# A change to a kernel

A Trainium2 kernel in Tile for eight cores. Each change is traced through the code before it is run; then its result is given, and at the end why.

## The inputs

From the reference program:

~~~python
D_MODEL = 2048
BATCH = 1
SEQ = 256
DEPTH = 1
MEM_LEN = 256
BRANCH_W = D_MODEL // 2
N_BRANCH = 4
MOBA_HEADS = 8
MOBA_HEAD_DIM = BRANCH_W // MOBA_HEADS
MOBA_BLOCK = 256
MOBA_TOPK = 3
MOBA_Q_CHUNK = 16
CONV_WIDTH = 3
DSA_HEADS = 8
DSA_HEAD_DIM = BRANCH_W // DSA_HEADS
IDX_HEADS = 4
IDX_DIM = 64
DSA_TOPK_MAX = 256
DSA_Q_CHUNK = 64
MEM_HEADS = 4
MEM_HEAD_DIM = BRANCH_W // MEM_HEADS
EPS = 1e-6
SPLIT_SIZES = (BRANCH_W,) * 14 + (IDX_HEADS * IDX_DIM, IDX_DIM, IDX_HEADS) + (D_MODEL,) * N_BRANCH
IN_COLS = 14 * BRANCH_W + IDX_HEADS * IDX_DIM + IDX_DIM + IDX_HEADS + N_BRANCH * D_MODEL
kernel_name = 'hybrid_moba_conv_dsa_memory_gated'
_drawn_inputs = setup_float32
def setup_float32(seed: int = 0) -> dict:
    key = jax.random.key(0)
    ks = jax.random.split(key, 11)
    f32 = jnp.float32
    x = jax.random.normal(ks[0], (BATCH, SEQ, D_MODEL), f32)
    mem = jax.random.normal(ks[1], (BATCH, MEM_LEN, D_MODEL), f32)
    ln_g = 1.0 + 0.02 * jax.random.normal(ks[2], (DEPTH, D_MODEL), f32)
    w_in = jax.random.normal(ks[3], (DEPTH, D_MODEL, IN_COLS), f32) * D_MODEL ** -0.5
    conv_w = jax.random.normal(ks[4], (DEPTH, CONV_WIDTH, BRANCH_W), f32) * CONV_WIDTH ** -0.5
    conv_b = 0.02 * jax.random.normal(ks[5], (DEPTH, BRANCH_W), f32)
    mem_ln_g = 1.0 + 0.02 * jax.random.normal(ks[6], (DEPTH, D_MODEL), f32)
    w_mem_kv = jax.random.normal(ks[7], (DEPTH, D_MODEL, 2 * BRANCH_W), f32) * D_MODEL ** -0.5
    w_branch = jax.random.normal(ks[8], (DEPTH, N_BRANCH, BRANCH_W, D_MODEL), f32) * BRANCH_W ** -0.5
    w_out = jax.random.normal(ks[9], (DEPTH, D_MODEL, D_MODEL), f32) * D_MODEL ** -0.5
    final_g = 1.0 + 0.02 * jax.random.normal(ks[10], (D_MODEL,), f32)
    return {'x': x, 'mem': mem, 'ln_g': ln_g, 'w_in': w_in, 'conv_w': conv_w, 'conv_b': conv_b,
            'mem_ln_g': mem_ln_g, 'w_mem_kv': w_mem_kv, 'w_branch': w_branch, 'w_out': w_out,
            'final_g': final_g}
def setup_float32(seed=0):
    import zlib
    import numpy as np
    out = dict(_drawn_inputs(seed))
    spreads = {}
    factors = {'ln_g': 3.618, 'conv_b': 34.32, 'mem_ln_g': 24.45, 'final_g': 8.206}
    for name, (base, spread) in spreads.items():
        noise = np.random.default_rng([zlib.crc32(name.encode()), seed]).standard_normal(out[name].shape)
        drawn = base * np.exp(spread * noise) if base else spread * noise
        out[name] = __import__('jax').numpy.asarray(drawn.astype(out[name].dtype))
    for name, factor in factors.items():
        out[name] = (out[name] * factor).astype(out[name].dtype)
    return out
def setup_inputs():
    return {k: jnp.asarray(v).astype(jnp.bfloat16) for k, v in setup_float32(0).items()}
~~~

## The kernel

This version passes the check below.

~~~python
import numpy as np
from concourse import mybir, bass
BF = mybir.dt.bfloat16
F32 = mybir.dt.float32
F16 = mybir.dt.float16
ALU = mybir.AluOpType
ACT = mybir.ActivationFunctionType
AX = mybir.AxisListType
BIG = 1.0e30
GONE = -3.0e38
EPS = 1e-6
BW = 1024
IDX0 = 14 * BW
GATE0 = IDX0 + 256 + 64 + 4
ISL = 82
U16 = mybir.dt.uint16
WARM = 5
def input_shard_spec():
    cols = ("core_a", "core_b", "hbm")
    return {
        "w_branch": (None, None, None, cols),
        "w_out": (None, None, cols),
    }
def kernel(tc, ins, outs):
    nc = tc.nc
    win = ins["w_in"][0].rearrange("(k p) c -> p k c", p=128)
    wmem = ins["w_mem_kv"][0].rearrange("(k p) c -> p k c", p=128)
    wbr = ins["w_branch"][0]
    wout = ins["w_out"][0].rearrange("(k p) c -> p k c", p=128)
    xv = ins["x"][0].rearrange("(t p) c -> p t c", p=128)
    mv_ = ins["mem"][0].rearrange("(t p) c -> p t c", p=128)
    ov = outs[0][0].rearrange("(t p) c -> p t c", p=128)
    V, S, G, T, D = nc.vector, nc.scalar, nc.gpsimd, nc.tensor, nc.sync
    tab = np.zeros((8, 128, 4), np.float32)
    for c in range(8):
        tab[c, :, 0] = 0.0 if c < 4 else -BIG
        tab[c, :, 1] = 0.0 if c < 4 else 1.0
        tab[c, :, 2] = 1.0 if c < 4 else 0.0
    flags_d = nc.inline_tensor(tab, name="core_flags")
    pid = D.partition_id()
    lo = pid % 4
    attn_col = D.snap((pid // 4) * (8 * BW) + lo * 256)
    gate_col = D.snap(pid * 256)
    with (
        tc.sbuf_pool(name="cst", bufs=1) as cst,
        tc.sbuf_pool(name="wp", bufs=10) as wp,
        tc.sbuf_pool(name="wk", bufs=2) as wk,
        tc.psum_pool(name="pt", bufs=2) as pt,
        tc.psum_pool(name="pa", bufs=4) as pa,
        tc.psum_pool(name="pm", bufs=2) as pm,
    ):
        every1 = cst.tile([128, 8, 2, 256], BF, name="every1")
        every2 = cst.tile([128, 8, 2, 256], BF, name="every2")
        parts = cst.tile([128, 8, ISL], F16, name="parts")
        isum = cst.tile([128, 8, ISL], F32, name="isum")
        every3 = [[cst.tile([128, 8, 128], BF, name=f"every3_{t}{c}") for c in range(2)] for t in range(2)]
        every4 = [cst.tile([128, 8, 258], U16, name=f"every4_{t}") for t in range(2)]
        shared = [every1, every2, parts, isum, *every3[0], *every3[1], *every4]
        with tc.collective(replica_groups=[list(range(8))], shared_outs=[a[:] for a in shared], sems=10) as cc:
            order = {mybir.EngineType.PE, mybir.EngineType.DVE, mybir.EngineType.Activation, mybir.EngineType.Pool}
            sched = tc.manual_schedule(engines=order)
            sched.__enter__()
            def send(i, dst, src, **pat):
                inc = cc.remote_dma_broadcast_einops(dst[:], src, remote_sem=cc.sems[i], **pat)
                cc.wait_inc(cc.sems[i], inc, acquire=[dst[:]])
            warm = cst.tile([128, 512], BF, name="warm")
            V.memset(warm[:], 0.0)
            identf = cst.tile([128, 128], F32, name="identf")
            G.memset(identf[:], 0.0)
            G.affine_select(out=identf[:], in_=identf[:], compare_op=ALU.not_equal, fill=1.0,
                            base=0, pattern=[[-1, 128]], channel_multiplier=1)
            wps = pm.tile([128, 512], F32, name="wps", tag="pm")
            for _ in range(WARM):
                T.matmul(wps[:], lhsT=warm[:, 0:128], rhs=warm[:], start=True, stop=True)
            identb = cst.tile([128, 128], BF, name="identb")
            identh = cst.tile([128, 128], F16, name="identh")
            ident2 = cst.tile([128, 128], BF, name="ident2")
            ones = cst.tile([128, 128], F32, name="ones")
            pw = cst.tile([128, 2], F32, name="pw")
            V.memset(ones[:], 1.0)
            V.memset(pw[:], -0.5)
            V.tensor_copy(identb[:], identf[:])
            V.tensor_copy(identh[:], identf[:])
            V.tensor_scalar(out=ident2[:], in0=identf[:], scalar1=2.0, scalar2=None, op0=ALU.mult)
            caus = []
            for t, w in ((0, 128), (1, 256)):
                c = cst.tile([128, w], F32, name=f"caus{t}")
                G.memset(c[:], 0.0)
                G.affine_select(out=c[:], in_=c[:], compare_op=ALU.is_ge, fill=-BIG,
                                base=128 * t, pattern=[[-1, w]], channel_multiplier=1)
                caus.append(c)
            u = cst.tile([128, 2, 258], F32, name="u")
            V.memset(u[:, :, 0:2], 0.0)
            ip = cst.tile([128, 2, ISL * 4], F16, name="ip")
            V.memset(ip[:, :, 324:ISL * 4], 0.0)
            vecx = cst.tile([16, 128], BF, name="vecx")
            vec = cst.tile([10, 128], BF, name="vec")
            vecz = cst.tile([16, 128], BF, name="vecz")
            xs = cst.tile([128, 2, 2048], BF, name="xs", tag="xsres")
            zs = cst.tile([128, 2, 2048], BF, name="zs", tag="zsg")
            S.dma_start(out=vecx[:], in_=ins["ln_g"][0].rearrange("(k p) -> k p", p=128))
            for i in range(4):
                D.dma_start(out=xs[:, :, i * 512:(i + 1) * 512], in_=xv[:, :, i * 512:(i + 1) * 512])
            fl = cst.tile([128, 4], F32, name="fl")
            def load_w(w, src, c, halves=4):
                n = 16 // halves
                for h in range(halves):
                    D.dma_start(out=w[:, h * n:(h + 1) * n, :], in_=src[:, h * n:(h + 1) * n, bass.ds(c, 256)])
            def wtile(name):
                return wp.tile([128, 16, 256], BF, name=name, tag="w")
            wq, wkk, wv, wg = [wtile(n) for n in ("wq", "wkk", "wv", "wg")]
            load_w(wq, win, attn_col)
            spid = S.partition_id()
            slo = spid % 4
            S.dma_start(out=vec[0:2, :], in_=ins["ln_g"][0][bass.ds(spid * 256, 256)].rearrange("(k p) -> k p", p=128))
            S.dma_start(out=vec[2:8, :],
                        in_=ins["conv_w"][0][:, bass.ds(slo * 256, 256)].rearrange("j (i p) -> j i p", p=128))
            S.dma_start(out=vec[8:10, :], in_=ins["conv_b"][0][bass.ds(slo * 256, 256)].rearrange("(i p) -> i p", p=128))
            xr = cst.tile([128, 2, 256], BF, name="xr")
            D.dma_start(out=xr[:], in_=xv[:, :, bass.ds(gate_col, 256)])
            iw = cst.tile([128, 2, 324], BF, name="iw")
            D.dma_start(out=iw[:], in_=win[:, bass.ds(pid * 2, 2), IDX0:IDX0 + 324])
            for j, w in enumerate((wkk, wv, wg)):
                load_w(w, win, attn_col + (j + 1) * BW, 4 if j == 0 else 8)
                if j == 0:
                    D.dma_start(out=fl[:], in_=flags_d[bass.ds(pid, 1), :, :].rearrange("o p c -> p (o c)"))
            w0, w1, w2, w3 = [wtile(n) for n in ("w0", "w1", "w2", "w3")]
            def arm(rows, gvec, s2, c0, c1, c2, c3):
                D.dma_start(out=vecz[:], in_=gvec.rearrange("(k p) -> k p", p=128))
                for t in range(2):
                    for h in range(2):
                        D.dma_start(out=zs[:, t, h * 1024:(h + 1) * 1024], in_=rows[:, t, h * 1024:(h + 1) * 1024])
                load_w(w0, win, c0)
                load_w(w1, win, c1)
                load_w(w2, s2, c2)
                load_w(w3, s2, c3)
            with tc.If(pid < 4) as cmp:
                arm(mv_, ins["mem_ln_g"][0], wmem, lo * 256 + 12 * BW, lo * 256 + 13 * BW, lo * 256, lo * 256 + BW)
            with cmp.Else():
                arm(xv, ins["ln_g"][0], win, lo * 256 + 4 * BW, lo * 256 + 7 * BW, lo * 256 + 5 * BW, lo * 256 + 6 * BW)
            BORD = (1, 3, 0, 2)
            wr = {}
            for b in BORD:
                wr[b] = wtile("wr")
                load_w(wr[b], win, gate_col + (GATE0 + 2048 * b))
            wbt = {}
            for pair in ((1, 3), (0, 2)):
                w = wtile("wbp")
                for i, b in enumerate(pair):
                    wbt[b] = w[:, 8 * i:8 * i + 8, :]
                    for h in range(2):
                        D.dma_start(out=wbt[b][:, 4 * h:4 * h + 4, :],
                                    in_=wbr[b].rearrange("(k p) c -> p k c", p=128)[:, 4 * h:4 * h + 4, :])
            fg = cst.tile([128, 256], BF, name="fg")
            D.dma_start(out=fg[:], in_=ins["final_g"][bass.ds(gate_col, 256)].partition_broadcast(128))
            wo = wtile("wo")
            for h in range(4):
                D.dma_start(out=wo[:, 4 * h:4 * h + 4, :], in_=wout[:, 4 * h:4 * h + 4, :])
            def vec_cols(src, n, name):
                p = pm.tile([128, 16], BF, name="vps", tag="pm")
                T.transpose(p[:, 0:n], src[:], identb[0:n, 0:n])
                o = cst.tile([128, n], F32, name=name)
                V.tensor_copy(o[:], p[:, 0:n])
                return o
            def sq_act(src, dst):
                junk = wk.tile([128, 1024], BF, name="junk", bufs=1)
                S.activation(out=junk[:], in_=src, func=ACT.Square, accum_out=dst)
            def sq_dve(src, dst):
                junk = wk.tile([128, 1024], BF, name="junk2", tag="th")
                V.scalar_tensor_tensor(out=junk[:], in0=src, scalar=1.0, in1=src, op0=ALU.mult, op1=ALU.mult, accum_out=dst)
            def rstd_of(st):
                n = st.shape[1]
                r = cst.tile([128, 2, n], F32, name="r" + st.tensor.name[:6])
                V.tensor_reduce(out=r[:, 0, :], in_=st, axis=AX.X, op=ALU.add)
                V.tensor_scalar(out=r[:, 0, :], in0=r[:, 0, :], scalar1=1.0 / 2048, scalar2=EPS, op0=ALU.mult, op1=ALU.add)
                G.tensor_tensor(out=r[:, 1, :], in0=r[:, 0, :], in1=pw[:, 0:n], op=ALU.pow)
                return r[:, 1, :]
            def half_T(ps, w, zT, i, ks=range(16)):
                for k in ks:
                    T.matmul(ps, lhsT=w[:, k, i * 128:(i + 1) * 128], rhs=zT[:, k, :], start=(k == 0), stop=(k == 15))
            def acc():
                return pa.tile([128, 2, 256], F32, name="acc", tag="acc")
            def proj_T(w, zT):
                ps = acc()
                for i in range(2):
                    half_T(ps[:, i, :], w, zT, i)
                return ps
            def evac(ps, name, eng):
                o = cst.tile([128, 2, 256], F16, name=name)
                (S.copy if eng is S else V.tensor_copy)(o[:], ps[:])
                return o
            def silu2(ps, name):
                th = wk.tile([128, 2, 256], F32, name="th")
                S.activation(out=th[:], in_=ps[:], func=ACT.Tanh, scale=0.5)
                r = cst.tile([128, 2, 256], F32, name=name)
                V.scalar_tensor_tensor(out=r[:], in0=th[:], scalar=1.0, in1=ps[:], op0=ALU.add, op1=ALU.mult)
                return r
            xT0 = cst.tile([128, 16, 256], F16, name="xT0", tag="xT0")
            qps = [pa.tile([128, 256], F32, name="qacc", tag="acc") for _ in range(2)]
            def q_part(q):
                for i in range(2):
                    half_T(qps[i][:], wq, xT0, i, range(4 * q, 4 * q + 4))
            for q in range(4):
                ps = pt.tile([128, 4, 256], BF, name="xps", tag="pt")
                for kk in range(4):
                    for t in range(2):
                        T.transpose(ps[:, kk, t * 128:(t + 1) * 128], xs[:, t, (4 * q + kk) * 128:(4 * q + kk + 1) * 128], identb[:])
                if q == 0:
                    gx = vec_cols(vecx, 16, "gx")
                for kk in range(4):
                    k = 4 * q + kk
                    if kk < 2:
                        V.tensor_scalar(out=xT0[:, k, :], in0=ps[:, kk, :], scalar1=gx[:, k:k + 1], scalar2=None, op0=ALU.mult)
                    else:
                        S.activation(out=xT0[:, k, :], in_=ps[:, kk, :], func=ACT.Copy, scale=gx[:, k:k + 1])
                if q > 1:
                    q_part(q - 2)
            q_part(2)
            q_part(3)
            xst = cst.tile([128, 2, 2], F32, name="xst")
            for t in range(2):
                sq_act(xs[:, t, 0:1024], xst[:, t, 0:1])
                sq_dve(xs[:, t, 1024:2048], xst[:, t, 1:2])
            rstd = rstd_of(xst[:])
            gv = vec_cols(vec, 10, "gv")
            xop = pt.tile([128, 2, 256], BF, name="xop", tag="pt")
            for t in range(2):
                for k in range(2):
                    T.transpose(xop[:, k, t * 128:(t + 1) * 128], xr[:, t, k * 128:(k + 1) * 128], identb[:])
            xoT = cst.tile([128, 2, 256], F16, name="xoT")
            for k in range(2):
                V.tensor_scalar(out=xoT[:, k, :], in0=xop[:, k, :], scalar1=gv[:, k:k + 1], scalar2=None, op0=ALU.mult)
            kps = acc()
            half_T(kps[:, 0, :], wkk, xT0, 0, range(0, 8))
            ias = [pm.tile([128, 324], F32, name="ia", tag="pm") for _ in range(2)]
            for t in range(2):
                for k in range(2):
                    T.matmul(ias[t][:], lhsT=xoT[:, k, t * 128:(t + 1) * 128], rhs=iw[:, k, :], start=(k == 0), stop=(k == 1))
            V.tensor_copy(ip[:, 0, 0:324], ias[0][:])
            S.copy(ip[:, 1, 0:324], ias[1][:])
            send(0, parts, ip[:].rearrange("p t c -> p (t c)"), rearrange="R p (S f) -> S p R f", sizes={"f": ISL})
            half_T(kps[:, 0, :], wkk, xT0, 0, range(8, 16))
            dg = cst.tile([128, 2, 128], F32, name="dg")
            bc = pm.tile([128, 256], F32, name="bcps", tag="pm")
            for t in range(2):
                V.tensor_scalar(out=dg[:, t, :], in0=identf[:], scalar1=rstd[:, t:t + 1], scalar2=None, op0=ALU.mult)
                T.matmul(bc[:, t * 128:(t + 1) * 128], lhsT=ones[:], rhs=dg[:, t, :], start=True, stop=True)
            half_T(kps[:, 1, :], wkk, xT0, 1)
            rbc = cst.tile([128, 256], F32, name="rbc")
            V.tensor_copy(rbc[:], bc[:])
            qT = cst.tile([128, 2, 256], F16, name="qT")
            SC = 128 ** -0.5
            for i in range(2):
                V.scalar_tensor_tensor(out=qT[:, i, :], in0=qps[i][:], scalar=SC, in1=rbc[:], op0=ALU.mult, op1=ALU.mult)
            xT = cst.tile([128, 16, 256], F16, name="xT")
            def x_norm(q, eng):
                eng.tensor_tensor(out=xT[:, 4 * q:4 * q + 4, :], in0=xT0[:, 4 * q:4 * q + 4, :],
                                  in1=rbc[:].unsqueeze(1).to_broadcast([128, 4, 256]), op=ALU.mult)
            x_norm(2, G)
            x_norm(3, G)
            x_norm(0, V)
            islc = cst.tile([128, ISL], F32, name="islc")
            V.tensor_reduce(out=islc[:], in_=parts[:].rearrange("p r f -> p f r"), axis=AX.X, op=ALU.add)
            send(1, isum, islc[:], repeat="R p f -> S p R f")
            kT = cst.tile([128, 2, 256], F16, name="kT")
            V.tensor_tensor(out=kT[:], in0=kps[:], in1=rbc[:].unsqueeze(1).to_broadcast([128, 2, 256]), op=ALU.mult)
            x_norm(1, V)
            vps = acc()
            for t in range(2):
                for k in range(16):
                    T.matmul(vps[:, t, :], lhsT=xT0[:, k, t * 128:(t + 1) * 128], rhs=wv[:, k, :],
                             start=(k == 0), stop=(k == 15))
            vv = cst.tile([128, 2, 256], F16, name="vv")
            for t in range(2):
                S.activation(out=vv[:, t, :], in_=vps[:, t, :], func=ACT.Copy, scale=rstd[:, t:t + 1])
            ia = isum[:].rearrange("p r f -> p (r f)").rearrange("p (t c) -> p t c", t=2)
            qi = cst.tile([128, 2, 256], F16, name="qi")
            ki = cst.tile([128, 2, 2, 64], F16, name="ki")
            wi = cst.tile([128, 2, 4], F32, name="wi")
            for t in range(2):
                S.activation(out=qi[:, t, :], in_=ia[:, t, 0:256], func=ACT.Copy, scale=rstd[:, t:t + 1])
                for d in range(2):
                    V.tensor_scalar(out=ki[:, t, d, :], in0=ia[:, t, 256:320], scalar1=rstd[:, t:t + 1], scalar2=None, op0=ALU.mult)
                V.tensor_scalar(out=wi[:, t, :], in0=ia[:, t, 320:324], scalar1=rstd[:, t:t + 1], scalar2=None, op0=ALU.mult)
            ips = pt.tile([128, 3, 256], F16, name="ips", tag="pt")
            for t in range(2):
                for b in range(2):
                    T.transpose(ips[:, b, t * 128:(t + 1) * 128], qi[:, t, b * 128:(b + 1) * 128], identh[:])
                T.transpose(ips[:, 2, t * 128:(t + 1) * 128], ki[:, t, :, :].rearrange("p a b -> p (a b)"), identh[:])
            iT = cst.tile([128, 3, 256], F16, name="iT")
            V.tensor_copy(iT[:], ips[:])
            gps = acc()
            sc = []
            for t, w in ((0, 128), (1, 256)):
                s_ = cst.tile([128, w], F32, name=f"sc{t}")
                sc.append(s_)
                for j in range(4):
                    lp = pm.tile([128, 256], F32, name="lp", tag="pm")
                    h0 = (j % 2) * 64
                    T.matmul(lp[:, 0:w], lhsT=iT[h0:h0 + 64, j // 2, t * 128:(t + 1) * 128], rhs=iT[h0:h0 + 64, 2, 0:w],
                             start=True, stop=True)
                    half_T(gps[:, t, :], wg, xT, t, range(4 * j, 4 * j + 4))
                    rl = wk.tile([128, 256], F32, name="rl")
                    S.activation(out=rl[:, 0:w], in_=lp[:, 0:w], func=ACT.Relu)
                    V.scalar_tensor_tensor(out=s_[:], in0=rl[:, 0:w], scalar=wi[:, t, j:j + 1],
                                           in1=(caus[t] if j == 0 else s_)[:], op0=ALU.mult, op1=ALU.add)
            ug1 = silu2(gps, "ug1")
            zst = cst.tile([128, 2, 2], F32, name="zst")
            for h in range(2):
                sq_act(zs[:, 0, h * 1024:(h + 1) * 1024], zst[:, 0, h:h + 1])
                sq_dve(zs[:, 1, h * 1024:(h + 1) * 1024], zst[:, 1, h:h + 1])
            zr = rstd_of(zst[:])
            xn = cst.tile([128, 2, 2048], F16, name="xn", tag="xsres")
            for t in range(2):
                G.tensor_scalar(out=xn[:, t, :], in0=zs[:, t, :], scalar1=zr[:, t:t + 1], scalar2=1.0, op0=ALU.mult, op1=ALU.mult)
            gz = vec_cols(vecz, 16, "gz")
            p0 = evac(proj_T(w0, xT), "p0", S)
            ups = acc()
            m8 = [cst.tile([128, 8], F32, name=f"m8{t}") for t in range(2)]
            def rounds(n):
                for _ in range(n):
                    for t in range(2):
                        V.max(out=m8[t][:], in_=sc[t][:])
                    for t in range(2):
                        V.match_replace(out=sc[t][:], in_to_replace=m8[t][:], in_values=sc[t][:], imm_value=GONE)
            zT = cst.tile([128, 16, 256], F16, name="zT", tag="xT0")
            rounds(2)
            half_T(ups[:, 0, :], w1, xT, 0, range(0, 8))
            for t in range(2):
                for h in range(2):
                    ps = pt.tile([128, 8, 128], F16, name="zps", tag="pt")
                    for kk in range(8):
                        T.transpose(ps[:, kk, :], xn[:, t, (8 * h + kk) * 128:(8 * h + kk + 1) * 128], identh[:])
                    if t == 0:
                        half_T(ups[:, 0, :], w1, xT, 0, range(8 + 4 * h, 12 + 4 * h))
                    else:
                        half_T(ups[:, 1, :], w1, xT, 1, range(8 * h, 8 * h + 8))
                    k0, ts = 8 * h, slice(t * 128, (t + 1) * 128)
                    V.tensor_tensor(out=zT[:, k0:k0 + 4, ts], in0=ps[:, 0:4, :],
                                    in1=gz[:, k0:k0 + 4].unsqueeze(2).to_broadcast([128, 4, 128]), op=ALU.mult)
                    for kk in range(4, 8):
                        S.activation(out=zT[:, k0 + kk, ts], in_=ps[:, kk, :], func=ACT.Copy, scale=gz[:, k0 + kk:k0 + kk + 1])
                    rounds(1)
            ug2 = silu2(ups, "ug2")
            rounds(2)
            bias = []
            for t, w in ((0, 128), (1, 256)):
                bt = cst.tile([128, w], F32, name=f"bias{t}")
                V.tensor_scalar(out=bt[:], in0=sc[t][:], scalar1=-2.0e38, scalar2=fl[:, 0:1], op0=ALU.is_gt, op1=ALU.mult)
                V.tensor_tensor(out=bt[:], in0=bt[:], in1=caus[t][:], op=ALU.add)
                bias.append(bt)
            p2 = evac(proj_T(w2, zT), "p2", S)
            TW = ((0, 0, 128), (1, 128, 256))
            sps = []
            for h in range(2):
                sp = pm.tile([128, 384], F32, name="sp", tag="pm")
                sps.append(sp)
                for t, o, w in TW:
                    T.matmul(sp[:, o:o + w], lhsT=qT[:, h, t * 128:(t + 1) * 128], rhs=kT[:, h, 0:w], start=True, stop=True)
            p3 = evac(proj_T(w3, zT), "p3", S)
            sm = cst.tile([128, 4, 3], F32, name="sm")
            e1 = cst.tile([128, 2, 384], F32, name="e1", tag="e1")
            pn1 = [cst.tile([128, 384], F16, name=f"pn1{h}") for h in range(2)]
            for h in range(2):
                for t, o, w in TW:
                    c = 2 * h + t
                    V.tensor_tensor(out=e1[:, h, o:o + w], in0=sps[h][:, o:o + w], in1=bias[t][:], op=ALU.add)
                    V.tensor_reduce(out=sm[:, c, 0:1], in_=e1[:, h, o:o + w], axis=AX.X, op=ALU.max, negate=True)
                    S.activation(out=e1[:, h, o:o + w], in_=e1[:, h, o:o + w], func=ACT.Exp, bias=sm[:, c, 0:1],
                                 accum_out=sm[:, c, 1:2])
            for h in range(2):
                V.reciprocal(sm[:, 2 * h:2 * h + 2, 2], sm[:, 2 * h:2 * h + 2, 1])
                for t, o, w in TW:
                    V.tensor_scalar(out=pn1[h][:, o:o + w], in0=e1[:, h, o:o + w], scalar1=sm[:, 2 * h + t, 2:3],
                                    scalar2=None, op0=ALU.mult)
            mvp = pt.tile([128, 2, 256], F16, name="mvp", tag="pt")
            for i in range(2):
                for s in range(2):
                    T.transpose(mvp[:, s, i * 128:(i + 1) * 128], p3[:, i, s * 128:(s + 1) * 128], identh[:])
            mvv = evac(mvp, "mvv", S)
            SM = 256 ** -0.5
            sm2 = cst.tile([128, 2, 4], F32, name="sm2")
            e2 = cst.tile([128, 2, 256], F32, name="e2", tag="e2")
            pn2 = cst.tile([128, 2, 256], F16, name="pn2")
            sp2 = pm.tile([128, 2, 256], F32, name="sp2", tag="pm")
            for t in range(2):
                for i in range(2):
                    T.matmul(sp2[:, t, :], lhsT=p0[:, i, t * 128:(t + 1) * 128], rhs=p2[:, i, :], start=(i == 0), stop=(i == 1))
            gates = cst.tile([128, 4, 2, 256], F32, name="gates", tag="zsg")
            def gate(b):
                ps = acc()
                for i in range(2):
                    half_T(ps[:, i, :], wr[b], xT, i)
                    yield
                S.activation(out=gates[:, b, :, :], in_=ps[:], func=ACT.Tanh, scale=0.5)
                yield
            g1 = gate(1)
            next(g1)
            V.tensor_reduce(out=sm2[:, :, 0], in_=sp2[:], axis=AX.X, op=ALU.max)
            V.tensor_scalar(out=sm2[:, :, 1], in0=sm2[:, :, 0], scalar1=-SM, scalar2=None, op0=ALU.mult)
            for t in range(2):
                S.activation(out=e2[:, t, :], in_=sp2[:, t, :], func=ACT.Exp, scale=SM, bias=sm2[:, t, 1:2],
                             accum_out=sm2[:, t, 2:3])
            V.reciprocal(sm2[:, :, 3], sm2[:, :, 2])
            for t in range(2):
                V.tensor_scalar(out=pn2[:, t, :], in0=e2[:, t, :], scalar1=sm2[:, t, 3:4], scalar2=None, op0=ALU.mult)
            pT = cst.tile([128, 2, 2, 256], F16, name="pT")
            for h in range(2):
                tp = pt.tile([128, 3, 128], F16, name="tp", tag="pt")
                for s in range(3):
                    T.transpose(tp[:, s, :], pn1[h][:, s * 128:(s + 1) * 128], identh[:])
                S.copy(pT[:, h, 0, :], tp[:, 0:2, :].rearrange("p a b -> p (a b)"))
                S.copy(pT[:, h, 1, 128:256], tp[:, 2, :])
            next(g1)
            y1 = cst.tile([128, 2, 256], BF, name="y1")
            op1 = pm.tile([128, 2, 256], F32, name="op1", tag="pm")
            for h in range(2):
                hs = slice(h * 128, (h + 1) * 128)
                T.matmul(op1[:, h, 0:128], lhsT=vv[:, 0, hs], rhs=pT[:, h, 0, 0:128], start=True, stop=True)
                for s in range(2):
                    T.matmul(op1[:, h, 128:256], lhsT=vv[:, s, hs], rhs=pT[:, h, s, 128:256], start=(s == 0), stop=(s == 1))
            V.scalar_tensor_tensor(out=y1[:], in0=op1[:], scalar=0.5, in1=ug1[:], op0=ALU.mult, op1=ALU.mult)
            send(2, every1, y1[:], repeat="R p i t -> S p R i t")
            pTm = cst.tile([128, 2, 256], F16, name="pTm")
            tpm = pt.tile([128, 2, 256], F16, name="tpm", tag="pt")
            for t in range(2):
                for s in range(2):
                    T.transpose(tpm[:, s, t * 128:(t + 1) * 128], pn2[:, t, s * 128:(s + 1) * 128], identh[:])
            S.copy(pTm[:], tpm[:])
            next(g1)
            g3 = gate(3)
            next(g3)
            V.tensor_tensor(out=u[:, :, 2:258], in0=p2[:], in1=p3[:], op=ALU.mult)
            cv = cst.tile([128, 2, 256], F32, name="cv", tag="e1")
            for i in range(2):
                cw = [gv[:, 2 + 2 * j + i:3 + 2 * j + i] for j in range(3)]
                V.tensor_scalar(out=cv[:, i, :], in0=u[:, i, 0:256], scalar1=cw[0], scalar2=gv[:, 8 + i:9 + i],
                                op0=ALU.mult, op1=ALU.add)
                for j in (1, 2):
                    V.scalar_tensor_tensor(out=cv[:, i, :], in0=u[:, i, j:j + 256], scalar=cw[j], in1=cv[:, i, :],
                                           op0=ALU.mult, op1=ALU.add)
            V.tensor_tensor(out=cv[:], in0=cv[:], in1=p0[:], op=ALU.mult)
            y2 = cst.tile([128, 2, 256], BF, name="y2")
            om = cst.tile([128, 2, 256], F32, name="om", tag="e2")
            op2 = pm.tile([128, 2, 256], F32, name="op2", tag="pm")
            for i in range(2):
                for s in range(2):
                    T.matmul(op2[:, i, :], lhsT=mvv[:, s, i * 128:(i + 1) * 128], rhs=pTm[:, s, :], start=(s == 0), stop=(s == 1))
            S.activation(out=om[:], in_=op2[:], func=ACT.Copy, scale=fl[:, 2:3])
            V.scalar_tensor_tensor(out=om[:], in0=cv[:], scalar=fl[:, 1:2], in1=om[:], op0=ALU.mult, op1=ALU.add)
            V.scalar_tensor_tensor(out=y2[:], in0=om[:], scalar=0.5, in1=ug2[:], op0=ALU.mult, op1=ALU.mult)
            send(3, every2, y2[:], repeat="R p i t -> S p R i t")
            next(g3)
            next(g3)
            for b in (0, 2):
                for _ in gate(b):
                    pass
            ysrc = {0: (every1, 0), 2: (every1, 4), 3: (every2, 0), 1: (every2, 4)}
            for t in range(2):
                ts = slice(t * 128, (t + 1) * 128)
                for c in range(2):
                    macc = wk.tile([128, 128], F32, name="macc")
                    mt = cst.tile([128, 128], BF, name=f"mt{t}{c}")
                    for n, b in enumerate(BORD):
                        ev, r0 = ysrc[b]
                        zp = pa.tile([128, 128], F32, name="zp", tag="acc")
                        for k in range(8):
                            T.matmul(zp[:], lhsT=wbt[b][:, k, c * 128:(c + 1) * 128], rhs=ev[:, r0 + k // 2, k % 2, ts],
                                     start=(k == 0), stop=(k == 7))
                        tm = macc if n == 0 else wk.tile([128, 128], F32, name="tm")
                        V.scalar_tensor_tensor(out=tm[:], in0=gates[:, b, c, ts], scalar=1.0, in1=zp[:],
                                               op0=ALU.add, op1=ALU.mult)
                        if n:
                            V.tensor_tensor(out=(mt if n == 3 else macc)[:], in0=macc[:], in1=tm[:], op=ALU.add)
                    send(4 + 2 * t + c, every3[t][c], mt[:], repeat="R p t -> S p R t")
            for t in range(2):
                og = cst.tile([128, 258], U16, name=f"og{t}")
                ssq = cst.tile([128, 4], F32, name=f"ossq{t}")
                po = pa.tile([128, 256], F32, name="po", tag="acc")
                T.matmul(po[:], lhsT=ident2[:], rhs=xr[:, t, :], start=True, stop=False)
                for c in range(2):
                    for r in range(8):
                        T.matmul(po[:], lhsT=every3[t][c][:, r, :], rhs=wo[:, 2 * r + c, :],
                                 start=False, stop=(c == 1 and r == 7))
                jk = wk.tile([128, 256], BF, name="jk")
                S.activation(out=jk[:], in_=po[:], func=ACT.Square, scale=0.5, accum_out=og[:, 256:258].bitcast(F32))
                V.scalar_tensor_tensor(out=og[:, 0:256].bitcast(BF), in0=po[:], scalar=0.5, in1=fg[:], op0=ALU.mult, op1=ALU.mult)
                send(8 + t, every4[t], og[:], repeat="R p c -> S p R c")
            for t in range(2):
                fs = cst.tile([128, 2], F32, name=f"fs{t}")
                V.tensor_reduce(out=fs[:, 0:1], in_=every4[t][:, :, 256:258].bitcast(F32).rearrange("p r o -> p o r"),
                                axis=AX.X, op=ALU.add)
                V.tensor_scalar(out=fs[:, 0:1], in0=fs[:, 0:1], scalar1=1.0 / 2048, scalar2=EPS, op0=ALU.mult, op1=ALU.add)
                G.tensor_tensor(out=fs[:, 1:2], in0=fs[:, 0:1], in1=pw[:, 0:1], op=ALU.pow)
                res = cst.tile([128, 2, 2048], BF, name="res", tag="xsres") if t == 0 else res
                rv = res[:, t, :].rearrange("p (r c) -> p r c", r=8)
                V.tensor_scalar(out=rv[:, 0:5, :], in0=every4[t][:, 0:5, 0:256].bitcast(BF), scalar1=fs[:, 1:2],
                                scalar2=None, op0=ALU.mult)
                S.activation(out=rv[:, 5:8, :], in_=every4[t][:, 5:8, 0:256].bitcast(BF), func=ACT.Copy, scale=fs[:, 1:2])
                D.dma_start(out=ov[:, t, :], in_=res[:, t, :])
            sched.__exit__(None, None, None)
~~~

## The check

Each version is built for the chip and then run in the instruction-level simulator with its race detector on. The run must end, and the outputs must be finite and agree with the reference within bounds. A version can fail by a data race, a semaphore race, a deadlock, NaN or inf, wrong values, a read of memory that it has not written, or a refusal by the build. The simulator fills memory that was never written with NaN and refuses most reads of bytes that still belong to an earlier tile. Tile gives a tile its slot at its first write; tiles of one tag take their slots in the order in which the code first writes them, while other ready work may be reordered; a deadlock over slots is found when the kernel is built. The race detector takes semaphore waits and drains, with what follows from them, as order. Queue order serves between TensorE's matmuls and transposes, except in the row-tile case below; on another engine it does not order a compute instruction's write after an earlier compute instruction's read, whatever the distance. It also counts as data races, when nothing orders them, two engines on one PSUM bank and 32-partition quadrant, reads included; two matmuls from different row tiles of one tiling mode into one bank and quadrant; and two Pool instructions in which different Q7 cores both read or both write the same 16 partitions, the cores being counted from each operand's start partition. A wait on an engine's compute instruction covers its earlier compute instructions. Most reads of SBUF or PSUM bytes last written under another tensor's name are refused, padding included.

## Change 1, to the kernel above

~~~diff
--- before.py
+++ after.py
@@ -43,7 +43,7 @@
     gate_col = D.snap(pid * 256)
     with (
         tc.sbuf_pool(name="cst", bufs=1) as cst,
-        tc.sbuf_pool(name="wp", bufs=10) as wp,
+        tc.sbuf_pool(name="wp", bufs=9) as wp,
         tc.sbuf_pool(name="wk", bufs=2) as wk,
         tc.psum_pool(name="pt", bufs=2) as pt,
         tc.psum_pool(name="pa", bufs=4) as pa,
@@ -99,6 +99,8 @@
             xs = cst.tile([128, 2, 2048], BF, name="xs", tag="xsres")
             zs = cst.tile([128, 2, 2048], BF, name="zs", tag="zsg")
             S.dma_start(out=vecx[:], in_=ins["ln_g"][0].rearrange("(k p) -> k p", p=128))
+            junk0 = cst.tile([128, 2], F32, name="junk0")
+            S.activation(out=junk0[:], in_=pw[:], func=ACT.Exp)
             for i in range(4):
                 D.dma_start(out=xs[:, :, i * 512:(i + 1) * 512], in_=xv[:, :, i * 512:(i + 1) * 512])
             fl = cst.tile([128, 4], F32, name="fl")
@@ -156,8 +158,8 @@
             wo = wtile("wo")
             for h in range(4):
                 D.dma_start(out=wo[:, 4 * h:4 * h + 4, :], in_=wout[:, 4 * h:4 * h + 4, :])
-            def vec_cols(src, n, name):
-                p = pm.tile([128, 16], BF, name="vps", tag="pm")
+            def vec_cols(src, n, name, pool=pm, tag="pm"):
+                p = pool.tile([128, 16], BF, name="vps", tag=tag)
                 T.transpose(p[:, 0:n], src[:], identb[0:n, 0:n])
                 o = cst.tile([128, n], F32, name=name)
                 V.tensor_copy(o[:], p[:, 0:n])
@@ -168,9 +170,9 @@
             def sq_dve(src, dst):
                 junk = wk.tile([128, 1024], BF, name="junk2", tag="th")
                 V.scalar_tensor_tensor(out=junk[:], in0=src, scalar=1.0, in1=src, op0=ALU.mult, op1=ALU.mult, accum_out=dst)
-            def rstd_of(st):
+            def rstd_of(st, name="rx"):
                 n = st.shape[1]
-                r = cst.tile([128, 2, n], F32, name="r" + st.tensor.name[:6])
+                r = cst.tile([128, 2, n], F32, name=name)
                 V.tensor_reduce(out=r[:, 0, :], in_=st, axis=AX.X, op=ALU.add)
                 V.tensor_scalar(out=r[:, 0, :], in0=r[:, 0, :], scalar1=1.0 / 2048, scalar2=EPS, op0=ALU.mult, op1=ALU.add)
                 G.tensor_tensor(out=r[:, 1, :], in0=r[:, 0, :], in1=pw[:, 0:n], op=ALU.pow)
@@ -201,18 +203,19 @@
                 for i in range(2):
                     half_T(qps[i][:], wq, xT0, i, range(4 * q, 4 * q + 4))
             for q in range(4):
-                ps = pt.tile([128, 4, 256], BF, name="xps", tag="pt")
+                psA = pt.tile([128, 2, 256], BF, name="xpsA", tag="pt")
+                psB = pm.tile([128, 2, 256], BF, name="xpsB", tag="pm")
                 for kk in range(4):
+                    ps = (psA, psB)[kk // 2]
                     for t in range(2):
-                        T.transpose(ps[:, kk, t * 128:(t + 1) * 128], xs[:, t, (4 * q + kk) * 128:(4 * q + kk + 1) * 128], identb[:])
+                        T.transpose(ps[:, kk % 2, t * 128:(t + 1) * 128], xs[:, t, (4 * q + kk) * 128:(4 * q + kk + 1) * 128], identb[:])
                 if q == 0:
-                    gx = vec_cols(vecx, 16, "gx")
-                for kk in range(4):
-                    k = 4 * q + kk
-                    if kk < 2:
-                        V.tensor_scalar(out=xT0[:, k, :], in0=ps[:, kk, :], scalar1=gx[:, k:k + 1], scalar2=None, op0=ALU.mult)
-                    else:
-                        S.activation(out=xT0[:, k, :], in_=ps[:, kk, :], func=ACT.Copy, scale=gx[:, k:k + 1])
+                    gx = vec_cols(vecx, 16, "gx", pa, "acc")
+                k = 4 * q
+                for kk in range(2):
+                    V.tensor_scalar(out=xT0[:, k + kk, :], in0=psA[:, kk, :], scalar1=gx[:, k + kk:k + kk + 1], scalar2=None, op0=ALU.mult)
+                for kk in range(2):
+                    S.activation(out=xT0[:, k + 2 + kk, :], in_=psB[:, kk, :], func=ACT.Copy, scale=gx[:, k + 2 + kk:k + 3 + kk])
                 if q > 1:
                     q_part(q - 2)
             q_part(2)
@@ -258,10 +261,10 @@
                                   in1=rbc[:].unsqueeze(1).to_broadcast([128, 4, 256]), op=ALU.mult)
             x_norm(2, G)
             x_norm(3, G)
-            x_norm(0, V)
             islc = cst.tile([128, ISL], F32, name="islc")
             V.tensor_reduce(out=islc[:], in_=parts[:].rearrange("p r f -> p f r"), axis=AX.X, op=ALU.add)
             send(1, isum, islc[:], repeat="R p f -> S p R f")
+            x_norm(0, V)
             kT = cst.tile([128, 2, 256], F16, name="kT")
             V.tensor_tensor(out=kT[:], in0=kps[:], in1=rbc[:].unsqueeze(1).to_broadcast([128, 2, 256]), op=ALU.mult)
             x_norm(1, V)
@@ -270,9 +273,6 @@
                 for k in range(16):
                     T.matmul(vps[:, t, :], lhsT=xT0[:, k, t * 128:(t + 1) * 128], rhs=wv[:, k, :],
                              start=(k == 0), stop=(k == 15))
-            vv = cst.tile([128, 2, 256], F16, name="vv")
-            for t in range(2):
-                S.activation(out=vv[:, t, :], in_=vps[:, t, :], func=ACT.Copy, scale=rstd[:, t:t + 1])
             ia = isum[:].rearrange("p r f -> p (r f)").rearrange("p (t c) -> p t c", t=2)
             qi = cst.tile([128, 2, 256], F16, name="qi")
             ki = cst.tile([128, 2, 2, 64], F16, name="ki")
@@ -289,30 +289,37 @@
                 T.transpose(ips[:, 2, t * 128:(t + 1) * 128], ki[:, t, :, :].rearrange("p a b -> p (a b)"), identh[:])
             iT = cst.tile([128, 3, 256], F16, name="iT")
             V.tensor_copy(iT[:], ips[:])
+            vv = cst.tile([128, 2, 256], F16, name="vv")
+            for t in range(2):
+                S.activation(out=vv[:, t, :], in_=vps[:, t, :], func=ACT.Copy, scale=rstd[:, t:t + 1])
             gps = acc()
-            sc = []
-            for t, w in ((0, 128), (1, 256)):
-                s_ = cst.tile([128, w], F32, name=f"sc{t}")
-                sc.append(s_)
-                for j in range(4):
-                    lp = pm.tile([128, 256], F32, name="lp", tag="pm")
+            sc = [cst.tile([128, w], F32, name=f"sc{t}") for t, w in ((0, 128), (1, 256))]
+            half_T(gps[:, 0, :], wg, xT, 0, range(0, 8))
+            lps, rls = [], []
+            for n, (t, w, js) in enumerate(((0, 128, (0, 1, 2, 3)), (1, 256, (0, 1)), (1, 256, (2, 3)))):
+                lp = pm.tile([128, len(js), w], F32, name="lp", tag="pm")
+                for i, j in enumerate(js):
                     h0 = (j % 2) * 64
-                    T.matmul(lp[:, 0:w], lhsT=iT[h0:h0 + 64, j // 2, t * 128:(t + 1) * 128], rhs=iT[h0:h0 + 64, 2, 0:w],
+                    T.matmul(lp[:, i, :], lhsT=iT[h0:h0 + 64, j // 2, t * 128:(t + 1) * 128], rhs=iT[h0:h0 + 64, 2, 0:w],
                              start=True, stop=True)
-                    half_T(gps[:, t, :], wg, xT, t, range(4 * j, 4 * j + 4))
-                    rl = wk.tile([128, 256], F32, name="rl")
-                    S.activation(out=rl[:, 0:w], in_=lp[:, 0:w], func=ACT.Relu)
-                    V.scalar_tensor_tensor(out=s_[:], in0=rl[:, 0:w], scalar=wi[:, t, j:j + 1],
-                                           in1=(caus[t] if j == 0 else s_)[:], op0=ALU.mult, op1=ALU.add)
-            ug1 = silu2(gps, "ug1")
-            zst = cst.tile([128, 2, 2], F32, name="zst")
-            for h in range(2):
-                sq_act(zs[:, 0, h * 1024:(h + 1) * 1024], zst[:, 0, h:h + 1])
-                sq_dve(zs[:, 1, h * 1024:(h + 1) * 1024], zst[:, 1, h:h + 1])
-            zr = rstd_of(zst[:])
+                rl = wk.tile([128, len(js), w], F32, name="rl", bufs=3)
+                S.activation(out=rl[:], in_=lp[:], func=ACT.Relu)
+                rls.append(rl)
+                if n < 2:
+                    half_T(gps[:, n, :], wg, xT, n, range(8, 16) if n == 0 else range(0, 16))
+            for n, (t, j) in enumerate(((0, 0), (0, 1), (1, 0), (0, 2), (1, 1), (0, 3), (1, 2), (1, 3))):
+                rl = rls[0][:, j, :] if t == 0 else rls[1 + j // 2][:, j % 2, :]
+                V.scalar_tensor_tensor(out=sc[t][:], in0=rl, scalar=wi[:, t, j:j + 1],
+                                       in1=(caus[t] if j == 0 else sc[t])[:], op0=ALU.mult, op1=ALU.add)
             xn = cst.tile([128, 2, 2048], F16, name="xn", tag="xsres")
             for t in range(2):
-                G.tensor_scalar(out=xn[:, t, :], in0=zs[:, t, :], scalar1=zr[:, t:t + 1], scalar2=1.0, op0=ALU.mult, op1=ALU.mult)
+                zst = cst.tile([128, 1, 2], F32, name=f"zst{t}")
+                for h in range(2):
+                    sq_act(zs[:, t, h * 1024:(h + 1) * 1024], zst[:, 0, h:h + 1])
+                zr = rstd_of(zst[:], f"zr{t}")
+                G.tensor_scalar(out=xn[:, t, :], in0=zs[:, t, :], scalar1=zr[:, 0:1], scalar2=1.0, op0=ALU.mult, op1=ALU.mult)
+                if t == 0:
+                    ug1 = silu2(gps, "ug1")
             gz = vec_cols(vecz, 16, "gz")
             p0 = evac(proj_T(w0, xT), "p0", S)
             ups = acc()
@@ -324,32 +331,42 @@
                     for t in range(2):
                         V.match_replace(out=sc[t][:], in_to_replace=m8[t][:], in_values=sc[t][:], imm_value=GONE)
             zT = cst.tile([128, 16, 256], F16, name="zT", tag="xT0")
-            rounds(2)
-            half_T(ups[:, 0, :], w1, xT, 0, range(0, 8))
-            for t in range(2):
-                for h in range(2):
-                    ps = pt.tile([128, 8, 128], F16, name="zps", tag="pt")
-                    for kk in range(8):
-                        T.transpose(ps[:, kk, :], xn[:, t, (8 * h + kk) * 128:(8 * h + kk + 1) * 128], identh[:])
-                    if t == 0:
-                        half_T(ups[:, 0, :], w1, xT, 0, range(8 + 4 * h, 12 + 4 * h))
-                    else:
-                        half_T(ups[:, 1, :], w1, xT, 1, range(8 * h, 8 * h + 8))
-                    k0, ts = 8 * h, slice(t * 128, (t + 1) * 128)
-                    V.tensor_tensor(out=zT[:, k0:k0 + 4, ts], in0=ps[:, 0:4, :],
-                                    in1=gz[:, k0:k0 + 4].unsqueeze(2).to_broadcast([128, 4, 128]), op=ALU.mult)
-                    for kk in range(4, 8):
-                        S.activation(out=zT[:, k0 + kk, ts], in_=ps[:, kk, :], func=ACT.Copy, scale=gz[:, k0 + kk:k0 + kk + 1])
+            p2s = [pa.tile([128, 256], F32, name="p2ps", tag="acc") for _ in range(2)]
+            def p2_part(q):
+                for i in range(2):
+                    half_T(p2s[i][:], w2, zT, i, range(4 * q, 4 * q + 4))
+            rounds(3)
+            half_T(ups[:, 0, :], w1, xT, 0)
+            for q in range(4):
+                ps = pt.tile([128, 4, 256], F16, name="zps", tag="pt")
+                k0 = 4 * q
+                for kk in range(4):
+                    for t in range(2):
+                        T.transpose(ps[:, kk, t * 128:(t + 1) * 128], xn[:, t, (k0 + kk) * 128:(k0 + kk + 1) * 128], identh[:])
+                if q % 2 == 0:
+                    for kk in range(4):
+                        S.activation(out=zT[:, k0 + kk, :], in_=ps[:, kk, :], func=ACT.Copy, scale=gz[:, k0 + kk:k0 + kk + 1])
+                else:
+                    V.tensor_tensor(out=zT[:, k0:k0 + 4, :], in0=ps[:],
+                                    in1=gz[:, k0:k0 + 4].unsqueeze(2).to_broadcast([128, 4, 256]), op=ALU.mult)
                     rounds(1)
+                if q < 2:
+                    half_T(ups[:, 1, :], w1, xT, 1, range(8 * q, 8 * q + 8))
+                else:
+                    p2_part(q - 2)
             ug2 = silu2(ups, "ug2")
-            rounds(2)
+            p2_part(2)
+            p2_part(3)
+            rounds(3)
             bias = []
             for t, w in ((0, 128), (1, 256)):
                 bt = cst.tile([128, w], F32, name=f"bias{t}")
                 V.tensor_scalar(out=bt[:], in0=sc[t][:], scalar1=-2.0e38, scalar2=fl[:, 0:1], op0=ALU.is_gt, op1=ALU.mult)
                 V.tensor_tensor(out=bt[:], in0=bt[:], in1=caus[t][:], op=ALU.add)
                 bias.append(bt)
-            p2 = evac(proj_T(w2, zT), "p2", S)
+            p2 = cst.tile([128, 2, 256], F16, name="p2")
+            for i in range(2):
+                S.copy(p2[:, i, :], p2s[i][:])
             TW = ((0, 0, 128), (1, 128, 256))
             sps = []
             for h in range(2):
@@ -358,6 +375,16 @@
                 for t, o, w in TW:
                     T.matmul(sp[:, o:o + w], lhsT=qT[:, h, t * 128:(t + 1) * 128], rhs=kT[:, h, 0:w], start=True, stop=True)
             p3 = evac(proj_T(w3, zT), "p3", S)
+            gates = cst.tile([128, 4, 2, 256], F32, name="gates", tag="zsg")
+            def gate(b):
+                ps = acc()
+                for i in range(2):
+                    half_T(ps[:, i, :], wr[b], xT, i)
+                    yield
+                S.activation(out=gates[:, b, :, :], in_=ps[:], func=ACT.Tanh, scale=0.5)
+                yield
+            g1 = gate(1)
+            next(g1)
             sm = cst.tile([128, 4, 3], F32, name="sm")
             e1 = cst.tile([128, 2, 384], F32, name="e1", tag="e1")
             pn1 = [cst.tile([128, 384], F16, name=f"pn1{h}") for h in range(2)]
@@ -386,16 +413,6 @@
             for t in range(2):
                 for i in range(2):
                     T.matmul(sp2[:, t, :], lhsT=p0[:, i, t * 128:(t + 1) * 128], rhs=p2[:, i, :], start=(i == 0), stop=(i == 1))
-            gates = cst.tile([128, 4, 2, 256], F32, name="gates", tag="zsg")
-            def gate(b):
-                ps = acc()
-                for i in range(2):
-                    half_T(ps[:, i, :], wr[b], xT, i)
-                    yield
-                S.activation(out=gates[:, b, :, :], in_=ps[:], func=ACT.Tanh, scale=0.5)
-                yield
-            g1 = gate(1)
-            next(g1)
             V.tensor_reduce(out=sm2[:, :, 0], in_=sp2[:], axis=AX.X, op=ALU.max)
             V.tensor_scalar(out=sm2[:, :, 1], in0=sm2[:, :, 0], scalar1=-SM, scalar2=None, op0=ALU.mult)
             for t in range(2):
~~~

### Trace

1. Hunks in order.
- `wp` `bufs=10` → 9; tag "w".
- `junk0`, an Exp of `pw` on ScalarE.
- `vec_cols` gains a pool and tag; `rstd_of` gains a name.
- `xps` is split into `psA` (tag "pt") and `psB` (tag "pm"); the `gx` transpose goes to tag "acc".
- `x_norm(0, V)` moves after `send(1, ...)`.
- `vv` evacuation moves after `iT`.
- Indexer scores: eight `lp` tiles become three (tag "pm"), `rl` gets `bufs=3`, and `gps` pieces are regrouped.
- The z statistics are split per t, all squares on ScalarE, with `ug1` inside the loop.
- `zT` is built by q, `p2` accumulates in `p2s` (tag "acc"), and the rounds are redistributed.
- `gates`, `gate` and the first `next(g1)` move up.

2. Does nine "w" slots form a cycle? First writes run wq, wkk, wv, wg, w0, w1, w2, w3, wr[1]: nine tiles. wr[3] waits for wq, wr[0] for wkk, wr[2] for wv, the first wbp for wg, the second for w0, and wo for w1. Those releases come from projections that need no later weight: w0 ends at `p0`, w1 at `ups`, while wr, wbp and wo are first needed after both. No cycle.

3. Space. Nine slots give back 16·256·2 = 8192 B per partition. `rl` goes from 2·1024 to 3·2048, which is +4096 B. The other additions are tiny tiles. SBUF use shrinks. PSUM stays at 2+4+2 banks; every new PSUM tile is at most 2048 B (`lp` [4,128] F32 = 2048, [2,256] F32 = 2048, `zps` 4·256·2 = 2048).

4. `junk0` reads `pw`, whose writer `V.memset(pw[:], -0.5)` is earlier and under that name. exp(-0.5) is finite and nobody reads the result. Closed.

5. Is the `psA`/`psB` split safe? At q=0, kk=0,1 go to psA and kk=2,3 to psB, at index kk%2. VectorE reads psA into k, k+1; ScalarE reads psB[0], psB[1] into k+2, k+3. At q=3, k=12, so columns 12..15 are written. The two readers are now in different banks. "pm" order is wps, four psB, gv's vps, ias: each is freed by an engine read that precedes the next need. "acc" order is gx's vps, qps0, qps1, kps, which is four; the next accumulator takes gx's freed bank. Closed.

6. Moved VectorE work: `islc` waits for every core's send 0, whose sources (`ip` copies) precede it on VectorE and ScalarE. `x_norm(0, V)` after it still precedes `half_T(gps...)`. `vv` after `qi` on ScalarE still precedes `op1`. Nothing here waits backwards.

7. The score block. The first trip is n=0, t=0, w=128, js=(0,1,2,3), one tile `lp` [128,4,128] F32, exactly one bank. The loop issues:
`T.matmul(lp[:, i, :], lhsT=iT[h0:h0 + 64, j // 2, ...], rhs=iT[h0:h0 + 64, 2, 0:w], ...)`
with `h0 = (j % 2) * 64`.
j=0: operands on partitions 0–63, output columns 0–127. j=1: partitions 64–127, columns 128–255. j=2: 0–63 again. j=3: 64–127. All outputs cover 128 partitions, so all four quadrants of one bank.

8. Are those different row tiles? The Trainium skill's TensorE page takes the row position from where lhsT and rhs start in SBUF. So j=0 sits at row 0 and j=1 at row 64, each with K=64: two row tiles of the same tiling mode (64 rows, 128 columns). The matmuls are adjacent in the inner loop; `half_T` on `gps` now runs only after that loop.

9. Does something order j=0 before j=1? Both are TensorE instructions, and TensorE's queue order serves except across row tiles. No engine reads `lp` between them; the Relu comes after all four. No wait or release falls between, since they write one tile. Tile leaves these two TensorE writes to one bank on queue order alone. Disjoint columns do not help: the Trainium skill's PSUM page says that writes from different row tiles of one tiling mode into one bank × quadrant collide, and measured error 1004 at four or more fp32 columns per matmul. Here there are 128.

10. What did the earlier form have? Each j had its own `lp`, and with two "pm" slots j=0 and j=1 lay in different banks; reuse of a bank by a later j waited for the Relu's read. That separation is removed by this hunk. The middle trip n=1 (t=1, w=256, j=0 at row 0, j=1 at row 64) repeats the conflict, as does n=2 with j=2, 3. This is a data race on a PSUM bank, on every core, independent of schedule.

11. The rest of that block: third `lp` waits on the first Relu, issued earlier on ScalarE; three `rl` tiles are live at once and there are three slots. `gps[:, 0]` gets k 0–7 then 8–15, then `gps[:, 1]` gets 0–15, so the second start flag clears only the bits of a finished group. The eight VectorE sums cover each (t, j) once, with j=0 seeded by `caus[t]`. Values would be right without the collision.

12. z statistics: `zst{t}` is [128,1,2], n=1, `r` is [128,2,1], `pw[:, 0:1]` matches, and `zr[:, 0:1]` is in range. Both columns of `zst` are written before the reduce. `xn` takes the "xsres" slot after the last reads of `xs`. Closed.

13. Rounds: 3 + 1 (q=1) + 1 (q=3) + 3 = 8, as 2+4+2 before, so 64 per row stays. `p2s[0]` and `p2s[1]` are separate banks; q=2 issues k 0–3, q=3 issues 4–7, then 8–11 and 12–15, after the `zT` columns they read. `ups[:, 1]` starts after `ups[:, 0]` ended. "acc" needs ups, p2s0, p2s1 at once: three of four, gps and p0 being freed by earlier ScalarE and VectorE reads. Closed.

14. `next(g1)` moved: its accumulator follows `p3`, whose bank and those of `p2s` are evacuated by earlier ScalarE copies. `gates` is first written at the Tanh, long after the last `zs` read. Three `next(g1)` remain in total. Closed.

15. Weighing: the only fault found is the row-tile collision of steps 7–10, present from the first score trip on any schedule. No build refusal or slot cycle was found ahead of it, and earlier stages close. The forecast is that the race detector reports two TensorE writes from row tiles 0 and 64 into one `lp` bank.

Verdict before the run: it fails with a data race (chance of passing: 4 in 100).

### Result

The version failed with a data race.

~~~text
concourse.bass_interp.WorkerRaceCondition: Worker process crashed during simulation: 1 (exit code 1), 2 (exit code 1), 3 (exit code 1), 4 (exit code 1), 5 (exit code 1), 6 (exit code 1), 7 (exit code 1), 8 (exit code 1)
Worker 1 raised bass_rust.PsumBankConflict: PSUM bank conflict (core 0): PE WRITE(lp_553) and the earlier PE WRITE(lp_553) both use PSUM bank 7, partitions 0-31, and nothing orders them: the earlier instruction is PE instruction #318 and engine PE is only synchronized with PE instructions through #300. PSUM collision: two Tensor Engine matmuls from different row tiles (stationary operands at SBUF partitions 0 and 64, tiling mode 64x128) write the same PSUM bank quadrant (partitions 0-127 and 0-127) without ordering. The PE array runs different row tiles of one tiling mode concurrently; on trn2 [cut]
Prior Instruction I-554 :  PE Matmult out=[dt.float32@lp_553_set:[[512, 128], [1, 128]]] in=[dt.float16@iT_537_set+512:[[768, 64], [1, 128]], dt.float16@iT_537_set:[[768, 64], [1, 128]]] start_tensor_calc=True stop_tensor_calc=True tile_size=(64, 128) tile_position=(0, 0) ldweights=False  layer=timed_kernel
Current Instruction I-555 :  PE Matmult out=[dt.float32@lp_553_set+128:[[512, 128], [1, 128]]] in=[dt.float16@iT_537_set+49664:[[768, 64], [1, 128]], dt.float16@iT_537_set+49152:[[768, 64], [1, 128]]] start_tensor_calc=True stop_tensor_calc=True tile_size=(64, 128) tile_position=(64, 0) ldweights=False  layer=timed_kernel
Prior Instruction Traceback:
File "kernel.py", line 303, in kernel
T.matmul(lp[:, i, :], lhsT=iT[h0:h0 + 64, j // 2, t * 128:(t + 1) * 128], rhs=iT[h0:h0 + 64, 2, 0:w],
~~~

## Trying a fix

Steps 7 to 10 found this fault: I-554 and I-555 are j=0 and j=1, from row tiles (0, 0) and (64, 0), both writing lp_553 in bank 7. The repair must give each lp heads of one parity only, for t=1 as well.

~~~diff
--- before.py
+++ after.py
@@ -297,5 +297,5 @@
             half_T(gps[:, 0, :], wg, xT, 0, range(0, 8))
             lps, rls = [], []
-            for n, (t, w, js) in enumerate(((0, 128, (0, 1, 2, 3)), (1, 256, (0, 1)), (1, 256, (2, 3)))):
+            for n, (t, w, js) in enumerate(((0, 128, (0, 2)), (0, 128, (1, 3)), (1, 256, (0, 2)), (1, 256, (1, 3)))):
                 lp = pm.tile([128, len(js), w], F32, name="lp", tag="pm")
                 for i, j in enumerate(js):
@@ -303,5 +303,5 @@
                     T.matmul(lp[:, i, :], lhsT=iT[h0:h0 + 64, j // 2, t * 128:(t + 1) * 128], rhs=iT[h0:h0 + 64, 2, 0:w],
                              start=True, stop=True)
-                rl = wk.tile([128, len(js), w], F32, name="rl", bufs=3)
+                rl = wk.tile([128, len(js), w], F32, name="rl", bufs=4)
                 S.activation(out=rl[:], in_=lp[:], func=ACT.Relu)
                 rls.append(rl)
@@ -309,5 +309,5 @@
                     half_T(gps[:, n, :], wg, xT, n, range(8, 16) if n == 0 else range(0, 16))
             for n, (t, j) in enumerate(((0, 0), (0, 1), (1, 0), (0, 2), (1, 1), (0, 3), (1, 2), (1, 3))):
-                rl = rls[0][:, j, :] if t == 0 else rls[1 + j // 2][:, j % 2, :]
+                rl = rls[2 * t + j % 2][:, j // 2, :]
                 V.scalar_tensor_tensor(out=sc[t][:], in0=rl, scalar=wi[:, t, j:j + 1],
                                        in1=(caus[t] if j == 0 else sc[t])[:], op0=ALU.mult, op1=ALU.add)
~~~

Each bank now receives matmuls from one row tile, and a bank is reused only after its Relu has read it. Four rl tiles have four slots, so no Relu waits for a later sum; the extra 2048 B per partition fits in the 8192 B that the ninth-slot cut freed, beside the earlier 4096 B. The index 2 * t + j % 2 with j // 2 picks each head once. The main risk is a later fault in the zT or gate hunks that the early stop hid. Chance of passing: 88 in 100.

The patched version passed the check.

The run confirms that one parity per `lp` clears the race in the simulator; the patched version was not run on a chip. The patch cures the fault without adding a wait inside a tile. It gives up part of the packing: four `lp` tiles and Relus instead of three, and 2048 B for a fourth `rl` slot. In "the ninth-slot cut" the slot removed is the tenth: nine remain. The later hunks passed only together.

## Why change 1 failed

The rule that decides: matmuls from different row tiles of one tiling mode may not write one bank and quadrant unordered, and TensorE queue order does not cover that case; the Trainium skill's PSUM page gives it. Before the change each j had its own `lp`, so neighbouring heads wrote different banks and a bank was reused only after a Relu had read it. On a chip the fault is real too: status 1004 (this kernel not run there).

The trace in hindsight. The forecast was right. Steps 7 and 8 decided it, and step 9 correctly refused disjoint columns as a defence.

Step 5 gives the "pm" order correctly as far as `ias`, but is false where it says that each of these tiles is freed by an engine read: no engine reads `wps`, which is free once its own warm-up matmuls are done. Step 8 is false where it says that `half_T` on `gps` runs only after the inner loop: k 0–7 of `gps[:, 0, :]` run before the first `lp`. None of them falls between the four matmuls, so its conclusion stands.

The patched version settles the open doubts on nine "w" slots, the moved `gates`, the rounds and `p2s`, in the simulator only. Step 14's early `next(g1)` was argued without a full list of the "acc" tiles; it and step 2's slot order stand in the patched version.

To carry over. When matmuls that had separate PSUM tiles are packed into one bank, compare the start partitions of their operands: K = 64 slices at 0 and 64 are different row tiles, and in one tiling mode they may not share a bank and quadrant without a wait or an explicit drain.
